# Start-up of the first layer: loading, splitting and multiplying the second key/value weight panel by halves

A Trainium2 kernel in raw Bass, reviewed for correctness before it was run.

## The reference

~~~python
import math
import jax, jax.numpy as jnp
from jax import lax
import numpy as np
D_MODEL = 1024
BATCH = 1
SEQ = 256
DEPTH = 2
CHUNK = 64
N_HEADS = 16
N_KV_HEADS = 4
HEAD_DIM = 64
GROUP = N_HEADS // N_KV_HEADS
ATTN_WIDTH = N_HEADS * HEAD_DIM
KV_WIDTH = N_KV_HEADS * HEAD_DIM
WINDOW = 128
WINDOW_CHUNKS = WINDOW // CHUNK
ROPE_THETA = 10000.0
LRU_WIDTH = D_MODEL
LRU_BLOCKS = 16
LRU_BLOCK_DIM = LRU_WIDTH // LRU_BLOCKS
CONV_WIDTH = 4
LRU_C = 8.0
D_FF = ((8 * D_MODEL // 3 + 255) // 256) * 256
IN_WIDTH = 2 * LRU_WIDTH + ATTN_WIDTH + 2 * KV_WIDTH + 2 * D_MODEL
EPS = 1e-6
NEG_INF = -1e30
kernel_name = "hawk_swa_sink_parallel_hybrid"
def rmsnorm(x, g):
    xf = x.astype(jnp.float32)
    y = xf * lax.rsqrt(jnp.mean(xf * xf, axis=-1, keepdims=True) + EPS)
    return (y * g.astype(jnp.float32)).astype(x.dtype)
def rope_tables(positions):
    inv_freq = ROPE_THETA ** (-jnp.arange(0, HEAD_DIM, 2, dtype=jnp.float32) / HEAD_DIM)
    ang = positions.astype(jnp.float32)[..., None] * inv_freq
    return jnp.cos(ang)[:, :, None, :], jnp.sin(ang)[:, :, None, :]
def apply_rope(x, cos, sin):
    xf = x.astype(jnp.float32)
    x1, x2 = xf[..., : HEAD_DIM // 2], xf[..., HEAD_DIM // 2:]
    out = jnp.concatenate([x1 * cos - x2 * sin, x2 * cos + x1 * sin], axis=-1)
    return out.astype(x.dtype)
def _lin_rec_combine(c1, c2):
    a1, b1 = c1
    a2, b2 = c2
    return a1 * a2, a2 * b1 + b2
def rglru_branch(u, gate, conv_w, conv_b, w_a, b_a, w_x, b_x, lam):
    B, S, _ = u.shape
    upad = jnp.pad(u, ((0, 0), (CONV_WIDTH - 1, 0), (0, 0)))
    uc = conv_b
    for k in range(CONV_WIDTH):
        uc = uc + upad[:, k:k + S] * conv_w[k]
    ub = uc.reshape(B, S, LRU_BLOCKS, LRU_BLOCK_DIM)
    r = jax.nn.sigmoid(jnp.einsum("bsnd,nde->bsne", ub, w_a) + b_a).reshape(B, S, LRU_WIDTH)
    i = jax.nn.sigmoid(jnp.einsum("bsnd,nde->bsne", ub, w_x) + b_x).reshape(B, S, LRU_WIDTH)
    log_a = -LRU_C * r.astype(jnp.float32) * jax.nn.softplus(-lam.astype(jnp.float32))
    a = jnp.exp(log_a)
    mult = jnp.sqrt(-jnp.expm1(2.0 * log_a))
    b = mult * i.astype(jnp.float32) * uc.astype(jnp.float32)
    _, h = lax.associative_scan(_lin_rec_combine, (a, b), axis=1)
    return (h * jax.nn.gelu(gate.astype(jnp.float32))).astype(u.dtype)
def _band(t, n_chunks):
    B, S, H, D = t.shape
    pad = (WINDOW_CHUNKS - 1) * CHUNK
    tp = jnp.pad(t, ((0, 0), (pad, 0), (0, 0), (0, 0)))
    tp = tp.reshape(B, n_chunks + WINDOW_CHUNKS - 1, CHUNK, H, D)
    return jnp.concatenate([tp[:, j:j + n_chunks] for j in range(WINDOW_CHUNKS)], axis=2)
def swa_sink_attention(q, k, v, cos, sin, sinks):
    B, S, _ = q.shape
    nC = S // CHUNK
    q = apply_rope(q.reshape(B, S, N_HEADS, HEAD_DIM), cos, sin)
    k = apply_rope(k.reshape(B, S, N_KV_HEADS, HEAD_DIM), cos, sin)
    v = v.reshape(B, S, N_KV_HEADS, HEAD_DIM)
    qc = q.reshape(B, nC, CHUNK, N_KV_HEADS, GROUP, HEAD_DIM)
    k_band = _band(k, nC)
    v_band = _band(v, nC)
    K = WINDOW_CHUNKS * CHUNK
    key_chunk = (jnp.arange(nC)[:, None] - (WINDOW_CHUNKS - 1)
                 + (jnp.arange(K) // CHUNK)[None, :])
    valid = (key_chunk >= 0)[:, None, :]
    s = jnp.einsum("bcqhgd,bckhd->bhgcqk", qc, k_band).astype(jnp.float32)
    s = jnp.where(valid, s * (1.0 / math.sqrt(HEAD_DIM)), NEG_INF)
    sink = jnp.broadcast_to(sinks.astype(jnp.float32).reshape(N_KV_HEADS, GROUP, 1, 1, 1),
                            s.shape[:-1] + (1,))
    p = jax.nn.softmax(jnp.concatenate([s, sink], axis=-1), axis=-1)[..., :-1]
    o = jnp.einsum("bhgcqk,bckhd->bcqhgd", p.astype(v.dtype), v_band)
    return o.reshape(B, S, ATTN_WIDTH)
def setup_inputs(seed: int = 0) -> dict:
    key = jax.random.key(seed)
    ks = jax.random.split(key, 24)
    f32 = jnp.float32
    def nrm(k, shape, fan_in):
        return jax.random.normal(k, shape, f32) * (fan_in ** -0.5)
    def gain(k):
        return 1.0 + 0.02 * jax.random.normal(k, (DEPTH, D_MODEL), f32)
    x = jax.random.normal(ks[0], (BATCH, SEQ, D_MODEL), f32)
    start = jax.random.randint(ks[1], (BATCH,), 0, 1024, dtype=jnp.int32) * CHUNK
    positions = start[:, None] + jnp.arange(SEQ, dtype=jnp.int32)[None, :]
    a0 = jax.random.uniform(ks[2], (DEPTH, LRU_WIDTH), f32, 0.9, 0.999)
    u0 = a0 ** (1.0 / LRU_C)
    lru_lambda = jnp.log(u0) - jnp.log1p(-u0)
    return {
        "x": x,
        "positions": positions,
        "pre_mix_g": gain(ks[3]),
        "w_in": nrm(ks[4], (DEPTH, D_MODEL, IN_WIDTH), D_MODEL),
        "conv_w": nrm(ks[5], (DEPTH, CONV_WIDTH, LRU_WIDTH), CONV_WIDTH),
        "conv_b": 0.01 * jax.random.normal(ks[6], (DEPTH, LRU_WIDTH), f32),
        "lru_wa": nrm(ks[7], (DEPTH, LRU_BLOCKS, LRU_BLOCK_DIM, LRU_BLOCK_DIM), LRU_BLOCK_DIM),
        "lru_ba": 0.01 * jax.random.normal(ks[8], (DEPTH, LRU_BLOCKS, LRU_BLOCK_DIM), f32),
        "lru_wx": nrm(ks[9], (DEPTH, LRU_BLOCKS, LRU_BLOCK_DIM, LRU_BLOCK_DIM), LRU_BLOCK_DIM),
        "lru_bx": 0.01 * jax.random.normal(ks[10], (DEPTH, LRU_BLOCKS, LRU_BLOCK_DIM), f32),
        "lru_lambda": lru_lambda,
        "attn_sinks": 0.5 * jax.random.normal(ks[11], (DEPTH, N_HEADS), f32),
        "w_pa": nrm(ks[12], (DEPTH, LRU_WIDTH, D_MODEL), LRU_WIDTH),
        "w_pb": nrm(ks[13], (DEPTH, ATTN_WIDTH, D_MODEL), ATTN_WIDTH),
        "w_o": nrm(ks[14], (DEPTH, D_MODEL, D_MODEL), D_MODEL),
        "post_mix_g": gain(ks[15]),
        "pre_ffn_g": gain(ks[16]),
        "w_ffn_gate": nrm(ks[17], (DEPTH, D_MODEL, D_FF), D_MODEL),
        "w_ffn_up": nrm(ks[18], (DEPTH, D_MODEL, D_FF), D_MODEL),
        "w_ffn_down": nrm(ks[19], (DEPTH, D_FF, D_MODEL), D_FF),
        "post_ffn_g": gain(ks[20]),
    }
def reference(x, positions, pre_mix_g, w_in, conv_w, conv_b, lru_wa, lru_ba, lru_wx, lru_bx,
              lru_lambda, attn_sinks, w_pa, w_pb, w_o, post_mix_g, pre_ffn_g,
              w_ffn_gate, w_ffn_up, w_ffn_down, post_ffn_g):
    cos, sin = rope_tables(positions)
    s1 = LRU_WIDTH
    s2 = s1 + LRU_WIDTH
    s3 = s2 + ATTN_WIDTH
    s4 = s3 + KV_WIDTH
    s5 = s4 + KV_WIDTH
    s6 = s5 + D_MODEL
    for l in range(DEPTH):
        xn = rmsnorm(x, pre_mix_g[l])
        proj = xn @ w_in[l]
        u_lru = proj[..., :s1]
        g_lru = proj[..., s1:s2]
        q = proj[..., s2:s3]
        k = proj[..., s3:s4]
        v = proj[..., s4:s5]
        gate_a = jax.nn.sigmoid(proj[..., s5:s6])
        gate_b = jax.nn.sigmoid(proj[..., s6:])
        y_a = rglru_branch(u_lru, g_lru, conv_w[l], conv_b[l], lru_wa[l], lru_ba[l],
                           lru_wx[l], lru_bx[l], lru_lambda[l]) @ w_pa[l]
        y_b = swa_sink_attention(q, k, v, cos, sin, attn_sinks[l]) @ w_pb[l]
        mixed = (gate_a * y_a + gate_b * y_b) @ w_o[l]
        x = x + rmsnorm(mixed, post_mix_g[l])
        h = rmsnorm(x, pre_ffn_g[l])
        f = (jax.nn.silu(h @ w_ffn_gate[l]) * (h @ w_ffn_up[l])) @ w_ffn_down[l]
        x = x + rmsnorm(f, post_ffn_g[l])
    return x
_drawn_inputs = setup_inputs
def setup_inputs(seed=0):
    import zlib
    import numpy as np
    out = dict(_drawn_inputs(seed))
    spreads = {}
    factors = {'lru_ba': 23.346, 'lru_bx': 8.0, 'attn_sinks': 8.0, 'post_ffn_g': 3.559}
    for name, (base, spread) in spreads.items():
        noise = np.random.default_rng([zlib.crc32(name.encode()), seed]).standard_normal(out[name].shape)
        drawn = base * np.exp(spread * noise) if base else spread * noise
        out[name] = __import__('jax').numpy.asarray(drawn.astype(out[name].dtype))
    for name, factor in factors.items():
        out[name] = (out[name] * factor).astype(out[name].dtype)
    return out
~~~

## The kernel before

This version passed the check below.

Parts that the change does not touch are left out, as marked.

~~~python
from contextlib import ExitStack
import numpy as np
import concourse.bass as bass
from concourse import mybir
P = 128
F32 = mybir.dt.float32
F32R = mybir.dt.float32r
I32 = mybir.dt.int32
ALU = mybir.AluOpType
ACT = mybir.ActivationFunctionType
AX = mybir.AxisListType
HEAD_DIM = 64
CHUNK = 64
ROPE_THETA = 10000.0
LRU_C = 8.0
EPS = 1e-6
GELU_CUBE = 0.044715
GELU_SCALE = 0.7978845608028654
WARM = 5
RAW = 3
RING = 4
PANEL = 2048
# ... lines 23 to 71 left out
def trunk(nc, x, positions, pre_mix_g, w_in, conv_w, conv_b, lru_wa, lru_ba, lru_wx, lru_bx,
          lru_lambda, attn_sinks, w_pa, w_pb, w_o, post_mix_g, pre_ffn_g, w_ffn_gate, w_ffn_up,
          w_ffn_down, post_ffn_g, out):
    _, S, D = x.shape
    DEPTH = w_in.shape[0]
    NT = S // P
    KD = D // P
    GROUPS = w_ffn_gate.shape[2] // 512
    TAIL_COL = 512 * GROUPS
    NH = attn_sinks.shape[1]
    NC = S // CHUNK
    CW = conv_w.shape[1]
    assert (S, D, NT, KD, NH, NC, CW) == (256, 1024, 2, 8, 16, 4, 4)
    assert w_ffn_gate.shape[2] == TAIL_COL + 256
    PLAN = panel_plan(GROUPS)
    NPAN = len(PLAN)
    AT = {name: n for n, name in enumerate(PLAN)}
    COL_U, COL_G, COL_Q, COL_KV, COL_GA, COL_GB = 0, 1024, 2048, 3072, 3584, 4608
    with ExitStack() as ctx:
        def sb(name, shape, dt=F32):
            return ctx.enter_context(nc.sbuf_tensor(name, shape, dt))
        def sem(name):
            return ctx.enter_context(nc.semaphore(name))
# ... lines 95 to 97 left out
        w_hi = sb("weights_hi", [P, RING, PANEL], F32R)
        w_lo = sb("weights_lo", [P, RING, PANEL], F32R)
        XA = [sb(f"act_a_{s}", [P, KD, S], F32R) for s in ("hi", "lo")]
        XB = [sb(f"act_b_{s}", [P, KD, S], F32R) for s in ("hi", "lo")]
# ... lines 102 to 104 left out
        UC = sb("lru_uc", [P, KD, S])
        IG = sb("lru_i", [P, KD, S])
        AG = sb("lru_a", [P, KD, S])
        KTOK = sb("k_tok", [P, NT, 4, P])
        VT = sb("v_tok", [P, NT, 256])
        VS = sb("v_shifted", [P, 256])
        QT = sb("q_feat", [P, KD, S])
        KT = sb("k_feat", [P, 4, S])
        GT = sb("temps", [P, 2, 512])
# ... lines 114 to 140 left out
        with nc.sbuf_tensor("q_tok", [P, NT, D], F32) as QTOK, nc.sbuf_tensor("lru_u", [P, KD, S + CW - 1], F32) as U:
# ... lines 142 to 182 left out
        work = [ctx.enter_context(nc.psum_tensor(f"work_{b}", [P, 512], F32)) for b in range(4)]
        acc = ctx.enter_context(nc.psum_tensor("acc", [P, 4, 512], F32))
# ... lines 185 to 193 left out
        SPLIT_AT = {n: [m for m in range(RING, NPAN) if max(m - RING, BEFORE[m]) == n] for n in range(NPAN)}
        LOADS = block_loads(PLAN)
        def read_last(load):
            name, j = load
            if name != "b":
                return AT[load]
            u = 7 * (j // 4)
            return (AT["s", u + 6], AT["s", u + 1], AT["s", u + 5], AT["s", u + 4])[j % 4]
        SLOTS = RAW + 2
        RAW_OF, LOADED_AT, PRIOR, total, holder = {}, {}, [], [0] * SLOTS, [None] * SLOTS
        for i, load in enumerate(LOADS):
            free = [s for s in range(SLOTS) if holder[s] is None and
                    (s < RAW or i >= LOADS.index(("b", 0)) + (0, 2)[s - RAW])]
# ... lines 207 to 210 left out
            PRIOR.append((s, holder[s]))
            holder[s] = read_last(load)
            total[s] += 32 if load[0] == "fgu" else 16
            RAW_OF[load], LOADED_AT[load] = s, total[s]
        assert [RAW_OF[LOADS[i]] for i in range(4)] == [0, 1, 2, 0]
        SOURCE = [(("b", 4 * (j // 7) + (0, 1, 0, 0, 3, 2, 0)[j % 7]) if name == "s" else (name, j)) for name, j in PLAN]
        RAWS = [RAW_OF[load] for load in SOURCE]
        LOADED = [LOADED_AT[load] for load in SOURCE]
        SUMS = {("s", 7 * u + i): 2 * u + m for u in range(2) for i, m in ((2, 1), (3, 2))}
        raw_loaded = [signal(f"raw_loaded_{s}", total[s]) for s in range(SLOTS)]
        summed = signal("block_sum_done", 4)
        sum_loaded = {5: signal("second_column_sum_loaded", 32), 6: signal("whole_sum_loaded", 32)}
# ... lines 223 to 294 left out
        vec_turned, vec_copied, sines_ready, sines_done, exp_ready, exp_done = (
            sem(n) for n in ("vec_turned", "vec_copied", "sines_ready", "sines_done", "exp_ready", "exp_done"))
        head_loaded, head_hi, head_normed = (
            sem(n) for n in ("first_half_loaded", "first_half_hi", "first_half_normed"))
        head_split = signal("first_half_split", 2)
        ones_done, gain_row, gain_spread = (sem(n) for n in ("ones_done", "gain_row_loaded", "gain_spread"))
        dve_step, act_step, pool_step, stored = (
            sem(n) for n in ("dve_step", "act_step", "pool_step", "stored"))
        USES = work_bank_uses(GROUPS)
        BANK = dict(USES)
# ... lines 305 to 308 left out
        PRODUCTS = [(0, 0), (0, 1)] + [p for c in (1, 3) for p in ((c, 0), (c + 1, 0), (c + 1, 1), (c, 1))]
        PRODUCTS += [(GROUPS, 0), (GROUPS, 1)]
        PRODUCT = {p: n + 1 for n, p in enumerate(PRODUCTS)}
        FREED_BY = {"xn": (xa_done, 0), "u": (u_done, 0), "gates": (gates_done, 0),
# ... lines 313 to 326 left out
                return acc[:, 2 + n % 2, :]
            if name == "pv":
                return acc[:, n, :]
            return work[BANK[name, n]]
        def score_bank(c):
            return 2 if c == 1 else 0
        def multiplied(name, c, t):
            first = {("kv", 0): 1, ("q0", 0): 2, ("pb", 1): 3, ("fg", 0): 5, ("fu", 0): 6}.get((name, c))
            if t == 0 and first:
                return tile0, first
            return panel_used, AT[name, 2 * c + 1] + 1
        UP_AT = {1: (1, 0), 4: (2, 0), 5: (2, 1), 6: (1, 1)}
        SCORES_AT = [("gelu", 0), ("gelu", 1), ("gate_b", 0), ("gate_b", 2)]
        SOFTMAX_AT = [("gelu", 1), ("gelu", 3), ("gate_b", 1), ("gate_b", 3)]
        TURNED_AT = {("fg", 2): 0, ("fg", 6): 1, ("s", 8): 2, ("fgu", 0): 3, ("fgu", 1): 4}
        NORM_ORDER = [2, 3, 4, 5, 6, 0, 7, 1]
        def for_layers(eng, layer):
            layer(0, True, DEPTH == 1)
            if DEPTH > 2:
                with eng.Fori(1, DEPTH - 1) as l:
                    layer(l, False, False)
            if DEPTH > 1:
                layer(DEPTH - 1, False, True)
        block = ctx.enter_context(nc.Block())
        @block.sync
        def _(sp):
            def load(l, n):
                name, j = LOADS[n]
                sig, slot = raw_loaded[RAW_OF[name, j]].sem, raw_slot(RAW_OF[name, j])
                if name == "fgu":
                    dst = slot.rearrange("p (k f) -> p k f", k=4)
                    for i, w in enumerate((w_ffn_gate, w_ffn_up)):
                        src = w[l][512 * j:512 * j + 512, TAIL_COL:TAIL_COL + 256]
                        sp.dma_start(dst[:, :, 256 * i:256 * i + 256],
                                     src.rearrange("(k p) f -> p k f", p=P)).then_inc(sig, 16)
                    return
                if name in ("u", "gelu"):
                    c = {"u": COL_U, "gelu": COL_G}[name] + 256 * j
                    src = w_in[l][:, c:c + 256]
                elif name == "b":
                    c = 512 * (2 * (j // 4) + 1 + (j % 4) // 2)
                    src = w_ffn_up[l][512 * (j % 2):512 * (j % 2) + 512, c:c + 512]
                elif name in ("wo", "down"):
                    src = (w_o if name == "wo" else w_ffn_down)[l][256 * j:256 * j + 256, :]
                else:
                    w, c = {"kv": (w_in, COL_KV), "q0": (w_in, COL_Q), "q1": (w_in, COL_Q + 512),
                            "gate_a": (w_in, COL_GA), "gate_b": (w_in, COL_GB), "pa": (w_pa, 0),
                            "pb": (w_pb, 0), "fg": (w_ffn_gate, 0), "fu": (w_ffn_up, 0)}[name]
                    c += 512 * (j // 2)
                    src = w[l][512 * (j % 2):512 * (j % 2) + 512, c:c + 512]
                sp.dma_start(slot.rearrange("p (k f) -> p k f", k=src.shape[0] // P),
                             src.rearrange("(k p) f -> p k f", p=P)).then_inc(sig, 16)
            def first_half(n, h):
                name, j = PLAN[n]
                src = w_in[0][512 * (j % 2) + 256 * h:512 * (j % 2) + 256 * h + 256, COL_KV:COL_KV + 512]
                return sp.dma_start(raw[:, n, 1024 * h:1024 * h + 1024].rearrange("p (k f) -> p k f", k=2),
                                    src.rearrange("(k p) f -> p k f", p=P))
            sp.dma_start(xres[:, 0, :], x[0, 0:P, :]).then_inc(x_loaded[0], 16)
            first_half(0, 0).then_inc(head_loaded, 16)
            first_half(0, 1).then_inc(raw_loaded[0].sem, 16)
            sp.dma_start(xres[:, 1, :], x[0, P:S, :]).then_inc(x_loaded[1], 16)
            load(0, 1)
            for i, part in enumerate((conv_w.rearrange("l c (k p) -> (l c k) p", p=P),
                                      conv_b.rearrange("l (k p) -> (l k) p", p=P),
                                      lru_ba.rearrange("l (k b) e -> (l k) (b e)", b=2),
                                      None,
                                      lru_lambda.rearrange("l (k p) -> (l k) p", p=P))):
                row = (0 if i == 0 else CW + i - 1) * DEPTH * KD
                if part is None:
                    for b in range(2):
                        sp.dma_start(vec_rows[row:row + DEPTH * KD, 64 - 64 * b:128 - 64 * b],
                                     lru_bx.rearrange("l (k b) e -> b (l k) e", b=2)[b]).then_inc(rows_loaded, 16)
                    continue
                sp.dma_start(vec_rows[row:row + part.shape[0], :], part).then_inc(rows_loaded, 16)
            load(0, 2)
            sp.dma_start(sink_rows[:, :, :], attn_sinks.rearrange("l h -> (l h)").partition_broadcast(P)
                         .rearrange("p (l h) -> p l h", l=DEPTH)).then_inc(sinks_loaded, 16)
            def layer(l, first, last):
                for n in range(RAW, len(LOADS)):
                    slot, last_read = PRIOR[n]
                    if last_read is not None:
                        sp.wait_ge(*split_done.at(l, last_read + 1))
                    elif slot == RAW:
                        sp.wait_ge(*x_done.at(l, 2))
                    else:
                        sp.wait_ge(*xs_summed.at(l, 4))
                    load(l, n)
                    if n == RAW:
                        if not first:
                            sp.wait_ge(*x_done.at(l - 1, 4))
                        for b in range(2):
                            for i, src in enumerate((lru_wa, lru_wx)):
                                sp.dma_start(gate_w[64 * b:64 * b + 64, :, 64 * i:64 * i + 64],
                                             src[l].rearrange("(k b) d e -> b d k e", b=2)[b]
                                             ).then_inc(gate_w_loaded.sem, 16)
                    if n == 4 + RING + RAW:
                        sp.dma_start(g_pre[:, :], pre_ffn_g[l].partition_broadcast(P)).then_inc(pre_loaded.sem, 16)
                        sp.dma_start(g_post[:, :], post_mix_g[l].partition_broadcast(P)).then_inc(post_loaded.sem, 16)
                    if LOADS[n] == ("fg", 3):
                        sp.wait_ge(*xs_done.at(l, 4))
                        sp.dma_start(g_post[:, :], post_ffn_g[l].partition_broadcast(P)).then_inc(post_loaded.sem, 16)
                        if not last:
                            sp.dma_start(g_pre[:, :], pre_mix_g[l + 1].partition_broadcast(P)
                                         ).then_inc(pre_loaded.sem, 16)
                if not last:
                    for n in range(RAW):
                        sp.wait_ge(*split_done.at(l, 1 + holder[n]))
                        load(l + 1, n)
            for_layers(sp, layer)
            sp.wait_ge(*x_done.at(DEPTH - 1, 3))
            sp.dma_start(out[0, 0:P, :], xres[:, 0, :]).then_inc(stored, 16)
            sp.wait_ge(half_updated, 1)
            sp.dma_start(out[0, P:S, 0:512], xres[:, 1, 0:512]).then_inc(stored, 16)
            sp.wait_ge(*x_done.at(DEPTH - 1, 4))
            sp.dma_start(out[0, P:S, 512:D], xres[:, 1, 512:D]).then_inc(stored, 16)
            sp.wait_ge(stored, 48)
        @block.gpsimd
        def _(pool):
            nc.gpsimd.memset(ones_rows, 1.0).then_inc(ones_done, 1)
            nc.gpsimd.memset(ident[:, :], 0.0).then_inc(pool_step, 1)
            nc.gpsimd.memset(eps_t[:, :], EPS).then_inc(pool_step, 1)
            nc.gpsimd.memset(eps4_t[:, :], 4 * EPS)
            nc.gpsimd.memset(mhalf[:, :], -0.5).then_inc(pool_step, 1)
# ... lines 450 to 552 left out
        def _(pe):
# ... lines 554 to 575 left out
            def keep_busy(n):
                for _ in range(n):
                    nc.tensor.transpose(work[3][:, 0:P], ident[:, :], ident[:, :])
            def turn_first(t):
                for h in range(2):
                    dst = claim(0, "xn", 2 * t + h)
# ... lines 582 to 589 left out
            keep_busy(WARM)
            turn_first(0)
            def layer(l, first, last_layer):
                def split_ready(n):
                    pe.wait_ge(*split_done.at(l, n + 1))
                def f_product(name, j, hi, lo):
                    n = AT[name, j]
                    dst = claim(l, name, j)
                    split_ready(n)
                    wh, wl = t_panel(w_hi, SLOT[n], KD), t_panel(w_lo, SLOT[n], KD)
                    for c in range(2):
                        o = dst[:, c * S:c * S + S]
# ... lines 602 to 612 left out
                def t_panel_product(name, j, dst, hi, lo, t, ks=range(4)):
                    n = AT[name, j]
                    wh, wl = t_panel(w_hi, SLOT[n], 4), t_panel(w_lo, SLOT[n], 4)
                    for k in ks:
                        last = t_products(dst, hi, lo, 4 * (j % 2) + k, t, wh[:, k, :], wl[:, k, :],
# ... lines 618 to 630 left out
                def tile_pass(t, parts, hi, lo, before_last=None, xa=None, halved=()):
                    for i, (name, j0, dst) in enumerate(parts):
                        if dst is None:
                            dst = claim(l, name, j0 + t)[:, :]
                        for j in (j0, j0 + 1):
# ... lines 636 to 640 left out
                            if t == 0 and name in halved:
                                pe.wait_ge(*head_split.at(l, j - j0 + 1))
                                t_panel_product(name, j, dst, hi, lo, t, range(2))
                                ks = range(2, 4)
# ... lines 645 to 651 left out
                def s_product(u, i):
                    n = AT["s", 7 * u + i]
                    wh, wl = t_panel(w_hi, SLOT[n], 4), t_panel(w_lo, SLOT[n], 4)
                    if i == 0:
                        dst = claim(l, "sa", u)
# ... lines 657 to 687 left out
                def row_panel(n, k0, hi, lo, t, first, final, halves=range(2)):
                    wh, wl = t_panel(w_hi, SLOT[n], 2), t_panel(w_lo, SLOT[n], 2)
                    for kk in range(2):
                        for half in halves:
# ... lines 692 to 743 left out
                                              UC[rows, c, :], start=True, stop=True)
                        last.then_inc(gates_mm.sem, 1)
                def turn_qk(m0, m1):
                    for m in range(m0, m1):
                        dst = bank("turn", m)
                        pe.wait_ge(*(rope_read.at(l, 3 + m) if m < 2 else qk_done.at(l, m - 1)))
                        pe.wait_ge(*roped.at(l, 6))
                        for k in range(4):
                            if m < 4:
                                t, h = m % 2, m // 2
                                src = QTOK[:, t, (4 * h + k) * P:(4 * h + k + 1) * P]
                            else:
                                src = KTOK[:, m - 4, k, :]
                            last = nc.tensor.transpose(dst[:, k * P:k * P + P], src, ident[:, :])
                        last.then_inc(qk_turned.sem, 1)
                def turn_m(c, t):
                    dst = claim(l, "turn_m", 2 * c + t)
                    pe.wait_ge(*m_done.at(l, 2 * c + t + 1))
                    for k in range(4):
                        last = nc.tensor.transpose(dst[:, k * P:k * P + P],
                                                   merged[:, t, 512 * c + k * P:512 * c + k * P + P], ident[:, :])
                    last.then_inc(m_turned.sem, 1)
                def turn_f(c):
                    for t in range(NT):
                        nk = 4 if c < GROUPS else 2
                        if nk == 4 or t == 0:
                            dst = claim(l, "turn_f", 2 * c + t)
                        pe.wait_ge(*f_up.at(l, PRODUCT[c, t]))
                        for k in range(nk):
                            col = (k + (t * nk if nk == 2 else 0)) * P
                            last = nc.tensor.transpose(dst[:, col:col + P],
                                                       f_prod_t[:, 2 * (c % 2) + t, k * P:k * P + P], ident[:, :])
                        if nk == 4 or t == 1:
                            last.then_inc(f_turned.sem, 1)
                def down_panel(j, t, first, final, halves=range(2)):
                    c = j // 2
                    if t == 0:
                        split_ready(AT["down", j])
                        pe.wait_ge(*f_done.at(l, min(2 * c + 2, 2 * GROUPS + 1)))
                    return row_panel(AT["down", j], 4 * (c % 2) + 2 * (j % 2), z_hi, z_lo, t, first, final,
                                     halves)
                def first_products():
                    def passed(j, half, weights, acts):
                        wp = t_panel(weights, SLOT[AT["kv", j]], 4)
                        for k in range(2 * half, 2 * half + 2):
                            last = mm(acc[:, 0, :], acts[:, 4 * j + k, 0:P], wp[:, k, :],
                                      start=(j, k) == (0, 0) and weights is w_hi and acts is xn_hi,
                                      stop=(j, k) == (1, 3) and weights is w_lo)
                        return last
                    pe.wait_ge(head_hi, 1)
                    pe.wait_ge(*xa_hi_done.at(l, 1))
                    passed(0, 0, w_hi, xn_hi)
                    pe.wait_ge(*head_split.at(l, 1))
                    passed(0, 0, w_lo, xn_hi)
                    pe.wait_ge(*xa_done.at(l, 1))
                    passed(0, 0, w_hi, xn_lo)
                    pe.wait_ge(*hi_done.at(l, 1))
                    passed(0, 1, w_hi, xn_hi)
                    passed(0, 1, w_hi, xn_lo)
                    split_ready(AT["kv", 0])
                    passed(0, 1, w_lo, xn_hi)
                    turn_first(1)
                    pe.wait_ge(head_hi, 2)
                    pe.wait_ge(*xa_hi_done.at(l, 2))
                    passed(1, 0, w_hi, xn_hi)
                    pe.wait_ge(*xa_done.at(l, 2))
                    passed(1, 0, w_hi, xn_lo)
                    pe.wait_ge(*head_split.at(l, 2))
                    passed(1, 0, w_lo, xn_hi)
                    pe.wait_ge(*hi_done.at(l, 2))
                    passed(1, 1, w_hi, xn_hi)
                    passed(1, 1, w_hi, xn_lo)
                    split_ready(AT["kv", 1])
                    passed(1, 1, w_lo, xn_hi).then_inc(tile0.sem, 1)
                    for j in range(2):
                        pe.wait_ge(*xa_done.at(l, 3 + j))
                        t_panel_product("kv", j, acc[:, 2, :], xn_hi, xn_lo, 1).then_inc(panel_used.sem, 1)
                        if j == 0:
                            pe.wait_ge(rows_loaded, 16 * 6)
                            nc.tensor.transpose(acc[:, 1, 0:P], vec_rows[:, :], ident[:, :]).then_inc(vec_turned, 1)
                    for j in range(2):
                        split_ready(AT["q0", j])
                        if j == 0:
                            pe.wait_ge(vec_copied, 1)
                        ins = t_panel_product("q0", j, acc[:, 1, :], xn_hi, xn_lo, 0)
                        if j == 1:
                            ins.then_inc(tile0.sem, 1)
                        t_panel_product("q0", j, acc[:, 3, :], xn_hi, xn_lo, 1).then_inc(panel_used.sem, 1)
                if first:
                    first_products()
                else:
                    for t in range(NT):
                        tile_pass(t, [("kv", 0, acc[:, 2 * t, :]), ("q0", 0, acc[:, 2 * t + 1, :])], xn_hi, xn_lo,
                                  (lambda: turn_x(l, 0, "xn", 1)) if t == 0 else None, xa=0, halved=("q0",))
                f_product("u", 0, xn_hi, xn_lo)
                f_product("u", 1, xn_hi, xn_lo)
                pe.wait_ge(*gate_w_loaded.at(l, 64))
                for j in range(2, 4):
                    f_product("u", j, xn_hi, xn_lo)
                    gates(2 * j - 4, 2 * j - 2)
                pe.wait_ge(*rope_read.at(l, 3 if first else 2))
                for j in range(2):
                    t_product("q1", j, [acc[:, 0, :], acc[:, 1, :]], xn_hi, xn_lo)
                    gates(4 + 2 * j, 6 + 2 * j)
                t_pair("gate_a", 0, xn_hi, xn_lo)
                turn_qk(0, 2)
                t_pair("gate_a", 1, xn_hi, xn_lo, between=lambda: turn_qk(2, 4))
                turn_qk(4, 6)
                f_product("gelu", 0, xn_hi, xn_lo)
                pe.wait_ge(*qk_done.at(l, 6))
                scores(0)
                scores(1)
                f_product("gelu", 1, xn_hi, xn_lo)
                f_product("gelu", 2, xn_hi, xn_lo)
                f_product("gelu", 3, xn_hi, xn_lo)
                turn_p(0)
                t_pair("gate_b", 0, xn_hi, xn_lo, between=lambda: (scores(2), turn_p(1)))
                t_pair("gate_b", 1, xn_hi, xn_lo, between=lambda: (scores(3), turn_p(2)))
                pe.wait_ge(*z_lo_done.at(l, 4))
                t_pair("pa", 0, z_hi, z_lo)
                turn_p(3)
                for c in range(NC):
                    pv_product(c)
                t_pair("pa", 1, z_hi, z_lo)
                pe.wait_ge(*o_done.at(l, 4))
                t_pair("pb", 0, xn_hi, xn_lo)
                for t in range(NT):
                    tile_pass(t, [("pb", 2, claim(l, "pb", 2 + t)[:, :])], xn_hi, xn_lo)
                    turn_m(t, 0)
                    if t == 0:
                        turn_m(0, 1)
                pe.wait_ge(*score_read.at(l, 8))
                pe.wait_ge(*pt_done.at(l, 8))
                for t in range(NT):
# ... lines 878 to 924 left out
                if last_layer:
                    for half in range(2):
                        for j in range(end - 3, end + 1):
                            last = down_panel(j, 1, False, j == end, range(half, half + 1))
                            if half == 1:
                                last.then_inc(panel_used.sem, 1)
                        if half == 0:
                            last.then_inc(half_multiplied, 1)
                else:
                    for j in range(end - 3, end + 1):
                        if j == end:
                            turn_x(l + 1, 0, "xn", 0)
                        down_panel(j, 1, False, j == end).then_inc(panel_used.sem, 1)
            for_layers(pe, layer)
        @block.scalar
        def _(act):
            step = [0]
            def own(ins):
                step[0] += 1
                ins.then_inc(act_step, 1)
                act.wait_ge(act_step, step[0])
            activate = nc.scalar.activation
            for h in range(2):
                act.dma_start(GT[64 * h:64 * h + 1, 0, :], pre_mix_g[0:1, 512 * h:512 * h + 512]).then_inc(gain_row, 16)
            act.dma_start(pos_i[:, :], positions.rearrange("a (t p) -> p (a t)", p=P),
                          allow_slow_non_contiguous=True).then_inc(pos_loaded, 16)
            def signalled(ins, sem, value):
                ins.then_inc(sem, 1)
                act.wait_ge(sem, value)
            def split_hi(l, n):
                if PLAN[n] in SUMS:
                    act.wait_ge(*summed.at(l, SUMS[PLAN[n]]))
                elif PLAN[n][0] == "s" and PLAN[n][1] % 7 in (5, 6):
                    act.wait_ge(*sum_loaded[PLAN[n][1] % 7].at(l, 16 * (PLAN[n][1] // 7) + 16))
                else:
                    act.wait_ge(*raw_loaded[RAWS[n]].at(l, LOADED[n]))
                activate(w_hi[:, SLOT[n], :], raw_slot(RAWS[n]), ACT.Copy).then_inc(hi_done.sem, 1)
            def mean_square(n, src, sem, value):
                scale = (2 if n in (3, 5) else 1) * D ** -0.5
                signalled(activate(junk[:, :], src, ACT.Square, scale=scale,
                                   accum_out=mean_sq[:, n:n + 1]), sem, value)
            def xa_hi(l, first, name, t, halves=range(2)):
                for h in halves:
                    m = first + 2 * t + h + 1
                    act.wait_ge(*turned.at(l, m))
                    activate(xn_hi[:, 4 * h:4 * h + 4, P * t:P * t + P],
                             bank(name, 2 * t + h)[:, :].rearrange("p (k s) -> p k s", k=4), ACT.Copy
                             ).then_inc(xa_hi_done.sem, 1)
            def half_hi(n, h):
                cols = slice(1024 * h, 1024 * h + 1024)
                return activate(w_hi[:, SLOT[n], cols], raw[:, n, cols], ACT.Copy)
            act.wait_ge(x_loaded[0], 16)
            mean_square(0, xres[:, 0, :], ms_done.sem, 1)
            act.wait_ge(head_loaded, 16)
            half_hi(0, 0).then_inc(head_hi, 1)
            xa_hi(0, 0, "xn", 0, range(1))
            act.wait_ge(*raw_loaded[0].at(0, LOADED[0]))
            half_hi(0, 1).then_inc(hi_done.sem, 1)
            act.wait_ge(x_loaded[1], 16)
            mean_square(1, xres[:, 1, :], ms_done.sem, 2)
            xa_hi(0, 0, "xn", 0, range(1, 2))
            act.wait_ge(*raw_loaded[1].at(0, LOADED[1]))
            half_hi(1, 0).then_inc(head_hi, 1)
            half_hi(1, 1).then_inc(hi_done.sem, 1)
            xa_hi(0, 0, "xn", 1)
            for n in range(2, 4):
                split_hi(0, n)
            act.wait_ge(exp_ready, 1)
            activate(sp_t[:, :, :], sp_s[:, :, :], ACT.Exp, scale=-1.0).then_inc(exp_done, 1)
            act.sem_clear(act_step)
            def layer(l, first, last_layer):
                step[0] = 0
                def done(ins, sig, n):
                    ins.then_inc(sig.sem, 1)
                def panels_hi(used):
                    for n in SPLIT_AT[used]:
                        act.wait_ge(*panel_used.at(l, used + 1))
                        split_hi(l, n)
                def sines():
                    act.wait_ge(sines_ready, 1)
                    activate(sin[:, :, 0, :], ang[:, :, :], ACT.Sin, scale=-1.0)
                    activate(sin[:, :, 1, :], ang[:, :, :], ACT.Sin)
                    activate(cos[:, :, :], digit[0][:, :, :], ACT.Sin).then_inc(sines_done, 1)
                def norm(m, n, src):
                    mean_square(n, src, *ms_done.at(l, m))
                def used(name, j):
                    act.wait_ge(*panel_used.at(l, AT[name, j] + 1))
                    return bank(name, j)[:, :]
                def two(t, j):
                    return t[:, 2 * j:2 * j + 2, :]
                def pair(ps):
                    return ps.rearrange("p (k s) -> p k s", k=2)
                def four(ps):
                    return ps.rearrange("p (k s) -> p k s", k=4)
                def decay(half):
                    cs = range(4 * half, 4 * half + 4)
                    for c in cs:
                        ins = activate(AG[:, c, :], h_lru[:, c, :], ACT.Exp, scale=vec[:, 8, c:c + 1])
                    own(ins)
                    for c in cs:
                        ins = activate(h_lru[:, c, :], h_lru[:, c, :], ACT.Tanh, scale=vec[:, 9, c:c + 1])
                    done(ins, a_done, half + 1)
                def gates(c0, c1):
                    for pair in range(c0, c1, 2):
                        act.wait_ge(*gates_mm.at(l, pair // 2 + 1))
                        for c in (pair, pair + 1):
                            cols = slice(S * (c - pair), S * (c - pair) + S)
                            ins = activate(h_lru[:, c, :], bank("gates", pair)[:, cols], ACT.Sigmoid,
                                           bias=vec[:, 5, c:c + 1])
                        done(ins, gates_done, pair + 1)
                        for c in (pair, pair + 1):
                            cols = slice(S * (c - pair), S * (c - pair) + S)
                            for b in range(2):
                                rows, at = slice(64 * b, 64 * b + 64), slice(64 - 64 * b, 128 - 64 * b)
                                ins = activate(IG[rows, c, :], bank("gates", pair + 1)[at, cols], ACT.Sigmoid,
                                               bias=vec[at, 6, c:c + 1])
                        done(ins, gates_done, pair + 2)
                def qk_copy(m0, m1):
                    for m in range(m0, m1):
                        act.wait_ge(*qk_turned.at(l, m + 1))
                        ps, t, h = bank("turn", m), m % 2, m // 2
                        if m < 4:
                            src = ps.rearrange("p (k c s) -> p k c s", k=4, c=2)
                            dst = q_rows[:, 2 * t:2 * t + 2, :].rearrange(
# ... lines 1049 to 1261 left out
        def _(dve):
# ... lines 1263 to 1273 left out
            def split_lo(l, n):
                dve.wait_ge(*hi_done.at(l, n + 1))
                v.tensor_tensor(w_lo[:, SLOT[n], :], raw_slot(RAWS[n]), bits(w_hi[:, SLOT[n], :]),
                                ALU.subtract).then_inc(split_done.sem, 1)
                name, j = PLAN[n]
                if name == "s" and j % 7 in (0, 2):
                    block_sum(l, j // 7, j % 7)
            def block_sum(l, u, i):
                to, what = {0: (0, 2), 2: (0, 3)}[i]
                dve.wait_ge(*raw_loaded[RAW_OF["b", 4 * u + what]].at(l, LOADED_AT["b", 4 * u + what]))
                into = raw_slot(RAW_OF["b", 4 * u + to])
                v.tensor_tensor(into, into, raw_slot(RAW_OF["b", 4 * u + what]), ALU.add).then_inc(summed.sem, 1)
# ... lines 1286 to 1298 left out
            def half_lo(n, h):
                cols = slice(1024 * h, 1024 * h + 1024)
                return v.tensor_tensor(w_lo[:, SLOT[n], cols], raw[:, n % RAW, cols], bits(w_hi[:, SLOT[n], cols]),
                                       ALU.subtract)
            def normed_first(t):
# ... lines 1304 to 1309 left out
            normed_first(0)
            dve.wait_ge(head_hi, 1)
            half_lo(0, 0).then_inc(head_split.sem, 1)
            dve.wait_ge(pos_loaded, 16)
            v.tensor_copy(pos_f[:, :], pos_i[:, :]).then_inc(pos_done, 1)
# ... lines 1315 to 1318 left out
            normed_first(1)
            dve.wait_ge(head_hi, 2)
            half_lo(1, 0).then_inc(head_split.sem, 1)
            dve.wait_ge(*hi_done.at(0, 2))
            half_lo(1, 1).then_inc(split_done.sem, 1)
# ... lines 1324 to 1336 left out
            def split_lo_halves(l, n):
                dve.wait_ge(*hi_done.at(l, n + 1))
                half_lo(n, 0).then_inc(head_split.sem, 1)
                half_lo(n, 1).then_inc(split_done.sem, 1)
            def layer(l, first, last_layer):
# ... lines 1342 to 1351 left out
                ROPES = [("kv", 0), ("kv", 1), ("q0", 0), ("q0", 1)] if first else \
# ... lines 1353 to 1761 left out
INS = ["x", "positions", "pre_mix_g", "w_in", "conv_w", "conv_b", "lru_wa", "lru_ba", "lru_wx", "lru_bx",
       "lru_lambda", "attn_sinks", "w_pa", "w_pb", "w_o", "post_mix_g", "pre_ffn_g", "w_ffn_gate",
       "w_ffn_up", "w_ffn_down", "post_ffn_g"]
def kernel(**inputs):
# ... lines 1766 to 1769 left out
    for name in INS:
        a = np.ascontiguousarray(inputs[name])
        arrays[f"in_{name}"] = a
        args.append(nc.dram_tensor(f"in_{name}", a.shape, mybir.dt.from_np(a.dtype), kind="ExternalInput").ap())
    shape = inputs["x"].shape
    args.append(nc.dram_tensor("out_0", shape, F32, kind="ExternalOutput").ap())
# ... lines 1776 to 1779 left out
~~~

## The change

The change shortens the start of the first layer. The second key/value panel now arrives as two half-panel DMAs, as the first panel already does, so ScalarE can round its first half before the whole panel has landed. TensorE starts on that half's high product before it transposes the second token tile. The product that needs the low part of that half moves later, so VectorE has more time to produce it.

~~~diff
--- before.py
+++ after.py
@@ -384,9 +384,10 @@
             sp.dma_start(xres[:, 0, :], x[0, 0:P, :]).then_inc(x_loaded[0], 16)
             first_half(0, 0).then_inc(head_loaded, 16)
             first_half(0, 1).then_inc(raw_loaded[0].sem, 16)
             sp.dma_start(xres[:, 1, :], x[0, P:S, :]).then_inc(x_loaded[1], 16)
-            load(0, 1)
+            first_half(1, 0).then_inc(head_loaded, 16)
+            first_half(1, 1).then_inc(raw_loaded[1].sem, 16)
             for i, part in enumerate((conv_w.rearrange("l c (k p) -> (l c k) p", p=P),
                                       conv_b.rearrange("l (k p) -> (l k) p", p=P),
                                       lru_ba.rearrange("l (k b) e -> (l k) (b e)", b=2),
                                       None,
@@ -801,19 +802,19 @@
                     passed(0, 1, w_hi, xn_hi)
                     passed(0, 1, w_hi, xn_lo)
                     split_ready(AT["kv", 0])
                     passed(0, 1, w_lo, xn_hi)
-                    turn_first(1)
                     pe.wait_ge(head_hi, 2)
                     pe.wait_ge(*xa_hi_done.at(l, 2))
                     passed(1, 0, w_hi, xn_hi)
+                    turn_first(1)
                     pe.wait_ge(*xa_done.at(l, 2))
                     passed(1, 0, w_hi, xn_lo)
-                    pe.wait_ge(*head_split.at(l, 2))
-                    passed(1, 0, w_lo, xn_hi)
                     pe.wait_ge(*hi_done.at(l, 2))
                     passed(1, 1, w_hi, xn_hi)
                     passed(1, 1, w_hi, xn_lo)
+                    pe.wait_ge(*head_split.at(l, 2))
+                    passed(1, 0, w_lo, xn_hi)
                     split_ready(AT["kv", 1])
                     passed(1, 1, w_lo, xn_hi).then_inc(tile0.sem, 1)
                     for j in range(2):
                         pe.wait_ge(*xa_done.at(l, 3 + j))
@@ -982,10 +983,11 @@
             half_hi(0, 1).then_inc(hi_done.sem, 1)
             act.wait_ge(x_loaded[1], 16)
             mean_square(1, xres[:, 1, :], ms_done.sem, 2)
             xa_hi(0, 0, "xn", 0, range(1, 2))
+            act.wait_ge(head_loaded, 32)
+            half_hi(1, 0).then_inc(head_hi, 1)
             act.wait_ge(*raw_loaded[1].at(0, LOADED[1]))
-            half_hi(1, 0).then_inc(head_hi, 1)
             half_hi(1, 1).then_inc(hi_done.sem, 1)
             xa_hi(0, 0, "xn", 1)
             for n in range(2, 4):
                 split_hi(0, n)
~~~

## The check

The check is the build for the chip, then a run in the instruction-level simulator with its race detector on. The run must end, and the outputs must be finite and agree with the reference within bounds. The ways it can end:

A. it passes
B. a data race: two accesses to the same memory (SBUF, PSUM or DRAM) that nothing orders, a PSUM bank conflict among them
C. a semaphore race: a wait that different increments can meet, or an increment or clear that is not ordered with a wait and can change what the wait sees
D. deadlock or hang: instructions wait on each other for ever, whether the build finds the cycle, the simulator stops, or the run times out
E. NaN or inf turns up in an output or on the way
F. wrong values: finite, but they differ from the reference by more than the check allows
G. a read of memory that was never written or still holds another tile's data, or an access out of bounds
H. the build refuses the kernel: no space, an operand or instruction that the hardware rules do not allow, or a check of the builder such as low-precision accumulation
I. the chip stops the program with an error

## The review, before the run

**Addresses and shapes.** `first_half(1, 0)` and `first_half(1, 1)` take rows 512–767 and 768–1023 of `w_in[0]` at `COL_KV`. They write `raw[:, 1, 0:1024]` and `raw[:, 1, 1024:2048]`. Together these are the bytes that `load(0, 1)` wrote, in slot 1, as the assert on `RAW_OF` fixes. Safe.

**`raw_loaded[1]`.** It still gains exactly 16 here, so `LOADED[1]` and all later counts hold. The slot's next load waits on `split_done`, which lies downstream of both halves' readers. Safe.

**`head_loaded`.** Before the change it had one DMA and one wait at 16. Now SP issues `first_half(0, 0).then_inc(head_loaded, 16)` and later `first_half(1, 0).then_inc(head_loaded, 16)`. Between them stand only other DMA starts, with no wait of any kind. ScalarE still has `act.wait_ge(head_loaded, 16)` and then runs `half_hi(0, 0)` on `raw[:, 0, 0:1024]`.

The total is 32, so 16 no longer identifies the first DMA. Both can be in flight together. The Trainium skill's "DMA: Bandwidth & Descriptors" says that completion is not FIFO per issuing engine. It also says that engines post their increments separately, so two in-flight DMAs on one semaphore can fill a count before the older has landed. For example, 15 engines of the first transfer and one of the second give 16, with one engine's share of panel 0 still missing.

Issue order on SP does not close this, and nothing on ScalarE holds back the second DMA. The later `act.wait_ge(head_loaded, 32)` is sound, because it needs both.

**Comparison with the rest of the visible code.** `x_loaded[0]` and `x_loaded[1]` are separate semaphores for two unordered loads. `rows_loaded` is waited only at its full 16 * 6, `gate_w_loaded` at its per-layer 64 and `stored` at 48. A reused `raw_loaded` slot has a `split_done` wait before the next increment. No other visible wait takes a partial count from unordered DMAs, so the earlier pass does not show that the detector tolerates one.

**Deadlock.** PE now waits for `head_hi` 2 and `xa_hi_done` 2 before `turn_first(1)`. On ScalarE, `half_hi(1, 0)` needs `turned` only up to 2, which `turn_first(0)` supplies. `xa_hi(0, 0, "xn", 1)`, which needs `turn_first(1)`, comes after it. `xa_done` 2 is still awaited after `turn_first(1)`, as before. No visible cycle.

**`head_hi`, `hi_done`, `head_split`.** Counts are unchanged. `half_hi(1, 0)` still raises `head_hi` to 2, and VectorE's `half_lo(1, 0)` waits for it. PE waits for `head_split` 2 before `passed(1, 0, w_lo, xn_hi)`. Safe.

**PSUM.** The group in `acc[:, 0, :]` starts in `passed(0, 0, w_hi, xn_hi)` and stops at the last matmul of `passed(1, 1, w_lo, xn_hi)`, which remains last. The transposes go to claimed `work` banks, in the same order of claims. Safe.

**Numerics.** The same six products for panel 1 are summed in another order. If the DMAs complete in issue order, the values agree. The danger is the missing guarantee, which a race detector judges from ordering rather than from one lucky timing.

**Least trust:** `act.wait_ge(head_loaded, 16)`. The consequence is also an unordered read of `raw`, but the ambiguous semaphore wait is the more direct finding. A second semaphore for panel 1's first half would remove it.

Chances: A 11%, B 6%, C 78%, D 2%, E 0.5%, F 1%, G 0.5%, H 0.5%, I 0.5%.

Forecast: C.

## The result

The version failed with a semaphore race.

~~~text
SemaphoreRace: Activation (I-5159) waits for semaphore $191 first_half_loaded >= 16, which can be met by SP (I-53) (incremented it to 16) and also by SP (I-56) (incremented it to 32): on hardware the wait may pass after either.
~~~

## The repair

A later version passed the same check. Against the failing version:

~~~diff
--- before.py
+++ after.py
@@ -288,20 +288,20 @@
         x_loaded = [sem(f"x_loaded_{t}") for t in range(NT)]
         tail_summed = sem("last_tile_squares_summed")
         rows_loaded, pos_loaded, sinks_loaded, history_done = (
             sem(n) for n in ("rows_loaded", "pos_loaded", "sinks_loaded", "history_done"))
         vec_ready = signal("layer_vectors_ready", 1)
         ident_done, pos_done = (sem(n) for n in ("ident_done", "pos_done"))
         angle_done = sem("angle_done")
         vec_turned, vec_copied, sines_ready, sines_done, exp_ready, exp_done = (
             sem(n) for n in ("vec_turned", "vec_copied", "sines_ready", "sines_done", "exp_ready", "exp_done"))
-        head_loaded, head_hi, head_normed = (
-            sem(n) for n in ("first_half_loaded", "first_half_hi", "first_half_normed"))
+        head_loaded, next_loaded, head_hi, head_normed = (
+            sem(n) for n in ("first_half_loaded", "second_panel_half_loaded", "first_half_hi", "first_half_normed"))
         head_split = signal("first_half_split", 2)
         ones_done, gain_row, gain_spread = (sem(n) for n in ("ones_done", "gain_row_loaded", "gain_spread"))
         dve_step, act_step, pool_step, stored = (
             sem(n) for n in ("dve_step", "act_step", "pool_step", "stored"))
         USES = work_bank_uses(GROUPS)
         BANK = dict(USES)
         USED_BEFORE, holds = {}, {}
         for use, b in USES:
             USED_BEFORE[use] = holds.get(b)
@@ -379,19 +379,19 @@
             def first_half(n, h):
                 name, j = PLAN[n]
                 src = w_in[0][512 * (j % 2) + 256 * h:512 * (j % 2) + 256 * h + 256, COL_KV:COL_KV + 512]
                 return sp.dma_start(raw[:, n, 1024 * h:1024 * h + 1024].rearrange("p (k f) -> p k f", k=2),
                                     src.rearrange("(k p) f -> p k f", p=P))
             sp.dma_start(xres[:, 0, :], x[0, 0:P, :]).then_inc(x_loaded[0], 16)
             first_half(0, 0).then_inc(head_loaded, 16)
             first_half(0, 1).then_inc(raw_loaded[0].sem, 16)
             sp.dma_start(xres[:, 1, :], x[0, P:S, :]).then_inc(x_loaded[1], 16)
-            first_half(1, 0).then_inc(head_loaded, 16)
+            first_half(1, 0).then_inc(next_loaded, 16)
             first_half(1, 1).then_inc(raw_loaded[1].sem, 16)
             for i, part in enumerate((conv_w.rearrange("l c (k p) -> (l c k) p", p=P),
                                       conv_b.rearrange("l (k p) -> (l k) p", p=P),
                                       lru_ba.rearrange("l (k b) e -> (l k) (b e)", b=2),
                                       None,
                                       lru_lambda.rearrange("l (k p) -> (l k) p", p=P))):
                 row = (0 if i == 0 else CW + i - 1) * DEPTH * KD
                 if part is None:
                     for b in range(2):
@@ -978,19 +978,19 @@
             mean_square(0, xres[:, 0, :], ms_done.sem, 1)
             act.wait_ge(head_loaded, 16)
             half_hi(0, 0).then_inc(head_hi, 1)
             xa_hi(0, 0, "xn", 0, range(1))
             act.wait_ge(*raw_loaded[0].at(0, LOADED[0]))
             half_hi(0, 1).then_inc(hi_done.sem, 1)
             act.wait_ge(x_loaded[1], 16)
             mean_square(1, xres[:, 1, :], ms_done.sem, 2)
             xa_hi(0, 0, "xn", 0, range(1, 2))
-            act.wait_ge(head_loaded, 32)
+            act.wait_ge(next_loaded, 16)
             half_hi(1, 0).then_inc(head_hi, 1)
             act.wait_ge(*raw_loaded[1].at(0, LOADED[1]))
             half_hi(1, 1).then_inc(hi_done.sem, 1)
             xa_hi(0, 0, "xn", 1)
             for n in range(2, 4):
                 split_hi(0, n)
             act.wait_ge(exp_ready, 1)
             activate(sp_t[:, :, :], sp_s[:, :, :], ACT.Exp, scale=-1.0).then_inc(exp_done, 1)
             act.sem_clear(act_step)
~~~

## Which parts matter

Each of these was run through the same check:

- only the part of the repair at lines 297 to 298 (from `head_loaded, head_hi, head_normed = (`) of the failing version: failed with a semaphore race, as before
- the repair without its part at lines 388 to 388 (from `first_half(1, 0).then_inc(head_loaded, 16)`) of the failing version: failed with a semaphore race, as before
- the repair without its part at lines 987 to 987 (from `act.wait_ge(head_loaded, 32)`) of the failing version: deadlocked ("DeadlockException: Deadlock detected! / simulate(): machine quiescent with 22 timeline(s) still parked — deadlock: /   core 0 I-477: parked on SemWait { wait: SyncWait { sync_type: semaphore, id: 181, ant_name: Some("layer_vectors_ready"), wait_mode: sem_ge_imm, wait_value: Some(1), wait_reg: None }, receive_overhead_ns: 8 }")

## Why

**The cause.** In the first layer's start-up, SP issues `first_half(0, 0).then_inc(head_loaded, 16)`. After two other DMA starts it issues the new line `first_half(1, 0).then_inc(head_loaded, 16)`. No wait stands between them, so both transfers can be in flight together.

Both raise the same semaphore, which ends at 32. ScalarE still runs the older line `act.wait_ge(head_loaded, 16)` before `half_hi(0, 0)`, which reads `raw[:, 0, 0:1024]`. That wait was exact while the semaphore had one DMA and could only reach 16. With two unordered DMAs, a count of 16 no longer names the first one.

**The message.** The tool reports `first_half_loaded >= 16`, "can be met by SP (I-53)" and "also by SP (I-56)". The names fit: `first_half_loaded` is the string behind `head_loaded`. The gap of three instruction numbers also fits, because `first_half(0, 1)` and the load of `xres[:, 1, :]` lie between the two issues. Matching the numbers to lines is an inference from that order. The simulator saw the counts rise to 16 and then 32, and objected to the missing order.

The later line `act.wait_ge(head_loaded, 32)` is not what is reported. It needs the full count of both DMAs.

**What the repair does.** It declares `next_loaded`, moves the increment of `first_half(1, 0)` to it, and makes ScalarE wait for `next_loaded` at 16 instead of `head_loaded` at 32. Each semaphore then has one DMA of 16 and one wait for 16 in the lines shown. This cures the fault and does not merely silence the check: full completion of exactly the needed transfer is now what each wait tests.

**What the part runs decide.**
- With only the declaration, the race stays. An unused semaphore changes nothing.
- Without the moved increment, the race stays, although the wait for 32 is gone. So the second increment on `head_loaded` is the cause, and the wait for 32 is not. In that variant no shown line raises `next_loaded`, so the new wait could not be met either; the race was reported first.
- Without the moved wait, the run deadlocks. `head_loaded` now reaches only 16, and `act.wait_ge(head_loaded, 32)` can never pass.

In that last variant the order is as follows. ScalarE's wait for 32 precedes `half_hi(1, 0).then_inc(head_hi, 1)`. PE's `pe.wait_ge(head_hi, 2)` precedes its transpose that raises `vec_turned`. So PE waits for ScalarE, and ScalarE waits for an increment that no shown line issues. It is starvation and not a cycle. The printed waiter, on `layer_vectors_ready`, is plausibly downstream of `vec_turned`, but the lines that raise it are left out.

All three parts therefore belong together: the moved increment removes the race, the moved wait keeps the program alive, and the declaration serves both.

**What is not at fault in itself.** The reordering on PE (`turn_first(1)` later, `head_split` 2 later) and the splitting of the panel into two DMAs both remain in the passing version.

**Not settled.** No run shows whether stale data would reach the output, or how often. Waiting for 32 before `half_hi(0, 0)` should also remove the ambiguity, but it would give up the early start on panel 0 (not run).

## On a chip

It could do harm: ScalarE could round part of `raw[:, 0, 0:1024]` before it has landed. This rests on the Trainium skill's "DMA: Bandwidth & Descriptors", which reports stale partitions seen on trn2 when two DMAs in flight shared one semaphore. No chip run of this kernel is shown, so how often the window would open here is unknown.

## The review in hindsight

The review named the cause and the right letter. The deciding step was to count both increments, "The total is 32, so 16 no longer identifies the first DMA", and then to look for an ordering on SP or ScalarE and find none.

It also separated the two waits correctly, calling the wait for 32 "sound, because it needs both". The part runs agree: the race survives when that wait is replaced and goes only when the second increment leaves `head_loaded`.

Its comparison with `x_loaded[0]` and `x_loaded[1]`, `rows_loaded` and `stored` answered, as far as the visible code goes, the suspicion that the earlier pass might mean the detector tolerates partial counts. The remedy it proposed, a second semaphore for panel 1's first half, is the one in the repair. No real flaw is found in its argument.

## What to carry to other kernels

When a change adds a DMA increment to an existing semaphore, go back to every older wait on that semaphore and ask whether its count still means one particular set of transfers. Issue order on one engine does not order completions, so a partial count over DMAs in flight together is ambiguous, while the full total of their increments needs all of them. Give each separately awaited transfer its own semaphore where the transfers can be in flight together, and move the increment and its wait together: here, moving only the increment deadlocked, and moving only the wait left the race.
